# A change to a kernel

A Trainium2 kernel in raw Bass. Each change is traced through the code before it is run; then its result is given, and at the end why.

## The inputs

From the reference program:

~~~python
D_MODEL = 1024
BATCH = 1
SEQ = 256
DEPTH = 2
N_MIXERS = 3
HEAD_DIM = 64
DIFF_HEADS = D_MODEL // (2 * HEAD_DIM)
ATTN_QBLOCK = 128
DIL_HEADS = D_MODEL // HEAD_DIM
DIL_PATTERNS = ((128, 1), (512, 4), (2048, 16))
DIL_QBLOCK = 64
RWKV_HEADS = D_MODEL // HEAD_DIM
DECAY_LORA = 64
AAA_LORA = 64
GATE_LORA = 128
MEM_LEN = 256
XATT_HEADS = 4
D_FF = 2816
CONV_WIDTH = 3
ALPHA = (2 * DEPTH) ** 0.25
BETA = (8 * DEPTH) ** -0.25
LN_EPS = 1e-5
GN_EPS = 64e-5
NEG_INF = -1e30
N_A = len(range(0, DEPTH, N_MIXERS))
N_B = len(range(1, DEPTH, N_MIXERS))
N_C = len(range(2, DEPTH, N_MIXERS))
GRID_W = 64
CTX_LEN = 256
N_MIXERS_2 = 2
EPS = 1e-6
SSD_EXPAND = 2
D_INNER = SSD_EXPAND * D_MODEL
SSD_HEADDIM = 64
SSD_HEADS = D_INNER // SSD_HEADDIM
SSD_GROUPS = 8
SSD_HPG = SSD_HEADS // SSD_GROUPS
SSD_STATE = 128
SSD_CONV_K = 5
SSD_CHUNK = 64
SSD_GN = SSD_GROUPS * SSD_STATE
SSD_CONV_DIM = D_INNER + 2 * SSD_GN
SSD_PROJ_DIM = D_INNER + SSD_CONV_DIM + 2 * SSD_HEADS
def setup_inputs(seed=0):
    out = dict(first_inputs(seed))
    for name, value in second_inputs(seed + 1).items():
        if name != "x":
            out[name + "_2"] = value
    return out
def setup_inputs(seed=0):
    import zlib
    import numpy as np
    out = dict(_drawn_inputs(seed))
    spreads = {}
    factors = {'diff_lambda': 5.956, 'ssd_d_skip_2': 8.0}
    for name, (base, spread) in spreads.items():
        noise = np.random.default_rng([zlib.crc32(name.encode()), seed]).standard_normal(out[name].shape)
        drawn = base * np.exp(spread * noise) if base else spread * noise
        out[name] = jnp.asarray(drawn.astype(out[name].dtype))
    for name, factor in factors.items():
        out[name] = (out[name] * factor).astype(out[name].dtype)
    return out
~~~

## The kernel

This version passes the check below. Parts that the changes do not touch are left out, as marked.

~~~python
import math
from contextlib import ExitStack, contextmanager
import concourse.bass as bass
import numpy as np
from concourse import mybir
F32 = mybir.dt.float32
F32R = mybir.dt.float32r
I32 = mybir.dt.int32
ALU = mybir.AluOpType
ACT = mybir.ActivationFunctionType
AX = mybir.AxisListType
P = 128
D = 1024
T = 256
NT = T // P
KC = D // P
SLAB = 2048
RING = 4
# ... lines 19 to 31 left out
NEG = 1e30
DI = 2048
SH = 32
SG = 8
# ... lines 36 to 61 left out
FIRST = {}
_at = 0
for _name, _n in STAGES:
    FIRST[_name] = _at
# ... lines 66 to 69 left out
PT = {}
# ... lines 71 to 78 left out
ROW = {}
_at = 0
for _name, _n in [("lambda", 256), ("subln", 128), ("dt_bias", 64), ("a_log", 64), ("d_skip", 32)]:
    ROW[_name] = slice(_at, _at + _n)
    _at += _n
NROW = _at
LNROWS = 14
MORE_SEMS = ["in_ctx", "in_wdt", "mod_ready", "n_ready", "abs_ready", "e_ready", "dA_ready",
# ... lines 87 to 93 stand in the diff
        self.n, self.local, self.per, self.i = {}, {}, None, None
    def now(self, key):
        base = self.n.get(key, 0)
        if self.per is None:
            return base
        step = self.per.get(key, 0)
# ... lines 100 to 117 left out
    def took(self, name, k=1):
        return self.up(("took", name), k)
    def own(self, name):
        return self.up(("own", name))
    def filled(self, b):
        return self.up(("bank", b))
    def freed(self, b):
        return self.up(("freed", b))
def build(nc, slabs, x_in, xT_in, memT_in, ctx_in, pt_in, row_in, ln_in, wdt_in, out):
    with ExitStack() as ctx:
        def sb(name, shape, dt=F32):
            return ctx.enter_context(nc.sbuf_tensor(name, shape, dt))
# ... lines 130 to 133 left out
        S = {name: ctx.enter_context(nc.semaphore(name)) for name in SEMS}
        landed = [ctx.enter_context(nc.semaphore(f"slab_landed{s}")) for s in range(RING)]
        full = {r: [ctx.enter_context(nc.semaphore(f"full_{r}{b}")) for b in range(8)]
                for r in ("act", "dve")}
        free = {r: [ctx.enter_context(nc.semaphore(f"free_{r}{b}")) for b in range(8)]
                for r in ("act", "dve")}
        bank = [ctx.enter_context(nc.psum_tensor(f"bank{b}", [P, 512], F32)) for b in range(8)]
# ... lines 141 to 143 left out
        ring = sb("ring", [P, RING, SLAB])
# ... lines 145 to 147 left out
        xT = xt2[:, :, T:2 * T]
        sideT = xt2[:, :, 0:T]
        ident = sb("ident", [P, P])
        dist0 = sb("dist0", [P, 2 * T])
        dist_at = aligned()
        dist = sb("dist", [P, NT, 2 * T])
        tri_at = aligned()
        tri = sb("tri", [P, 4, NT, T])
        lnrow = sb("lnrow", [P, 2, D])
        pt = sb("pt", [P, NPT])
        row = sb("row", [P, NROW])
        small = sb("small", [P, 576])
        mod = sb("mod", [P, 2, 6, 8, 2])
        sc_in = sb("sc_in", [P, KC, 32])
        xlat = sb("xlat", [P, KC, T])
        arena_at = aligned()
        arena = sb("arena", [P, 28672])
        def cut(at, *dims):
            n = int(np.prod(dims))
            assert at + n <= 28672, (at, dims)
            v = arena[:, at:at + n]
            if len(dims) == 2:
                return v.rearrange("p (a b) -> p a b", a=dims[0])
            if len(dims) == 3:
                return v.rearrange("p (a b c) -> p a b c", a=dims[0], b=dims[1])
            return v
# ... lines 174 to 186 left out
        half16 = small[:, 136:152]
# ... lines 188 to 190 left out
        dtn = small[:, 312:568].rearrange("p (t h) -> p t h", t=4)
        epsb = small[:, 568:569]
        sub_col = small[:, 230:231]
        qscale = small[:, 184:192]
        tok_i = small[:, 192:200].bitcast(I32)
        tok_f = small[:, 200:206]
# ... lines 197 to 203 stand in the diff
        sS = xlat.rearrange("p a b -> p (a b)").rearrange("p (s c) -> p s c", s=2)
# ... lines 205 to 224 left out
        def part(name, at, *dims):
            return nc.alloc_sbuf_tensor_at(name, [P, *dims], F32R, offset=at)
        w_lo = part("w_lo", ring_at, RING, SLAB)
        w_hi = part("w_hi", arena_at + 4 * 20480, RING, SLAB)
        x_hi = part("x_hi", arena_at + 4 * 18432, KC, T)
# ... lines 230 to 233 left out
        h_lo = part("h_lo", arena_at + 4 * FC * T, FC, T)
        diff_i = cut(15360, 512).bitcast(I32)
        key_i = cut(15872, T).bitcast(I32)
# ... lines 237 to 244 stand in the diff
        cT = cut(12288, SG, T)
# ... lines 246 to 252 stand in the diff
        cact = cut(25088, 4, 512)
        xw = [cut(25088, 4, T), cut(26112, 4, T), sideT[:, 0:4, :], sideT[:, 4:8, :]]
        ring_y = [sideT[:, 0:2, :], sideT[:, 2:4, :]]
        ring_z = [sideT[:, 4:6, :], sideT[:, 6:8, :]]
# ... lines 257 to 262 left out
        yT_hi = part("yT_hi", arena_at, 16, T)
        yT_lo = part("yT_lo", arena_at + 4 * 18432, 16, T)
# ... lines 265 to 267 left out
        def half_slab(t, c):
# ... lines 269 to 287 stand in the diff
        diag = [cut(at, CONF_K, P) for at in (14336, 20480)]
# ... lines 289 to 297 left out
        def modulation(v, L, layer):
            v.wait_ge(full["dve"][4], L.filled(4))
            bias = pt[:, PT[f"ada_b{layer}"]].unsqueeze(2).to_broadcast([P, 48, 2])
            v.tensor_tensor(mod[:, layer, :, :, :].rearrange("p a c s -> p (a c) s"),
                            bank[4][:, 0:96].rearrange("p (a s) -> p a s", s=2), bias,
                            ALU.add).then_inc(free["dve"][4], 1)
            v.wait_ge(free["dve"][4], L.freed(4))
        def more_pool(pool, L, rstd, ln_rows, lo, los):
            def lo_half(c):
                pool.wait_ge(S["hi_ready"], L.took("hi_ready"))
                pool.tensor_tensor(half_slab(w_lo, c), half_slab(ring, c), half_of(c)[:, :, :].bitcast(F32),
                                   ALU.subtract).then_inc(S["lo_ready"], 1)
            def lo_swo(j):
                s = (FIRST["swo"] + j) % RING
                for h in range(2):
                    c = slice(h * SLAB // 2, (h + 1) * SLAB // 2)
                    pool.wait_ge(S["hi_ready"], L.took("hi_ready"))
                    pool.tensor_tensor(w_lo[:, s, c], ring[:, s, c], w_swo[j % 4][:, c].bitcast(F32),
                                       ALU.subtract).then_inc(S["lo_ready"], 1)
            def bias_load(k):
                pool.dma_start(lnrow[:, 1:2, :], ln_in[:, k:k + 1, :].to_broadcast([P, 1, D])
                               ).then_inc(S["in_ln"], 16)
            for c in range(4):
                lo_half(c)
            rstd()
# ... lines 323 to 330 stand in the diff
                                            (ALU.is_gt, 1), (ALU.is_gt, -1)]):
                pool.affine_select(out=tri[:, m, :, :], in_=tri[:, m, :, :], compare_op=op,
                                   fill=0.0, base=0, pattern=[[-sign * P, NT], [sign, T]],
                                   channel_multiplier=-sign).then_inc(S["consts"], 1)
# ... lines 335 to 343 stand in the diff
            lo("h0", 1)
# ... lines 345 to 371 left out
        def more_vector(v, L, step, network, split_x, by_chunks, norm_stats, norm_scale):
# ... lines 373 to 424 left out
            def rms_var(acc2, width):
                v.tensor_scalar(var2, acc2, 1.0 / width, EPS, ALU.mult, ALU.add) \
                    .then_inc(S["var_ready"], 1)
                v.wait_ge(S["var_ready"], L.own("var_ready"))
# ... lines 429 to 442 left out
            for q in range(4):
# ... lines 444 to 446 left out
                v.tensor_tensor(s_lo[:, ck, 0:T], sideT[:, ck, :], s_hi[:, 0, ck, :].bitcast(F32),
                                ALU.subtract).then_inc(S["c_split"], 1)
# ... lines 449 to 452 left out
            v.wait_ge(S["sq_ready"], L.took("sq_ready"))
# ... lines 454 to 457 left out
            v.wait_ge(S["sq_ready"], L.took("sq_ready"))
# ... lines 459 to 461 left out
            for q in range(4):
                v.wait_ge(free["act"][4 + q], marks["latT"][4 + q])
                ck = slice(2 * q, 2 * q + 2)
                step(v.tensor_copy(s_hi[:, 1, ck, :], xlat[:, ck, :]))
# ... lines 466 to 472 stand in the diff
                u, m, z, z2, s, e = tmp
                v.wait_ge(full["dve"][7], L.filled(7))
                v.tensor_tensor(u, bank[7][:, 0:256].rearrange("p (t h) -> p t h", t=4),
                                row[:, ROW["dt_bias"]].unsqueeze(1).to_broadcast([P, 4, 64]),
                                ALU.add).then_inc(free["dve"][7], 1)
                v.wait_ge(free["dve"][7], L.freed(7))
# ... lines 479 to 499 left out
            def sums_of_time():
                v.wait_ge(full["dve"][5], L.filled(5))
                v.tensor_copy(cumN, bank[5][:, 0:256]).then_inc(free["dve"][5], 1)
                v.wait_ge(free["dve"][5], L.freed(5))
                v.tensor_scalar(nac, cumN[:, 0:128].rearrange("p (t h) -> p t h", t=NT),
# ... lines 505 to 511 stand in the diff
                                     eN[:, 128:256].rearrange("p (t h) -> p t h", t=NT),
# ... lines 513 to 551 left out
            def heads4(ap):
                return ap.rearrange("p t (h e) -> p t h e", h=4)
            for g in range(4):
                states(g)
            for j in range(4):
# ... lines 557 to 562 left out
                ins.then_inc(free["dve"][j], 1)
# ... lines 564 to 598 stand in the diff
                v.wait_ge(S["y_hi"], L.took("y_hi"))
# ... lines 600 to 653 stand in the diff
            network("h0")
# ... lines 655 to 658 left out
            for j in range(KC):
                v.wait_ge(free["act"][j % 4], marks["pw1"][j % 4] + j // 4 + 1)
# ... lines 661 to 734 left out
        def more_scalar(a, L, copy_out, proj_T, proj_N, x_to_T, network, hi):
# ... lines 736 to 760 left out
            def hi_swo(j):
                g = FIRST["swo"] + j
                a.wait_ge(landed[g % RING], 16 * (g // RING + 1))
                for h in range(2):
                    c = slice(h * SLAB // 2, (h + 1) * SLAB // 2)
                    a.activation(w_swo[j % 4][:, c], ring[:, g % RING, c], ACT.Copy) \
                        .then_inc(S["hi_ready"], 1)
            def first_tap(dst, src, j):
                scw, scb = PT["scw"].start + 64 + j, PT["scb"].start + j
                return a.activation(dst, src, ACT.Identity, scale=pt[:, scw:scw + 1],
                                    bias=pt[:, scb:scb + 1])
# ... lines 772 to 774 left out
            for tt in range(NT):
                a.wait_ge(S["x_ready"], marks["x_ready"] + 2 * (tt + 1))
                a.activation(junk[tt], x[:, tt, :], ACT.Square, accum_out=sq[:, 1, tt:tt + 1]) \
                    .then_inc(S["sq_ready"], 1)
# ... lines 779 to 781 left out
            a.activation(expA, row[:, ROW["a_log"]], ACT.Exp).then_inc(S["a_step"], 1)
            for j in range(24 + 2):
                if j == 1:
                    copy_out(7, dtT[:, T:2 * T], bank[7][:, 0:T])
                if j < 24:
                    a.wait_ge(full["act"][j % 4], L.filled(j % 4))
                    first_tap(cpre[:, j % 4, :], bank[j % 4][:, :], j).then_inc(S["pre0_ready"], 1)
                    hi_half(j + 4)
                if j == 3:
                    a.wait_ge(S["abs_ready"], L.took("abs_ready"))
                    a.activation(tmp[5], tmp[4], ACT.Exp, scale=-1.0).then_inc(S["e_ready"], 1)
                if j >= 2:
# ... lines 794 to 801 stand in the diff
                if j == 7:
                    a.wait_ge(S["cum_ready"], L.took("cum_ready"))
# ... lines 804 to 817 stand in the diff
                    part = slice(c * T, (c + 1) * T)
                    first_tap(cpre[:, j, part], bank[j][:, part], 24 + 2 * j + c) \
                        .then_inc(S["pre0_ready" if c else "a_step"], 1)
# ... lines 821 to 823 left out
                a.wait_ge(free["dve"][j], marks["conv"][j] + 7)
                a.activation(cT[:, 2 * j:2 * j + 2, :], cpre[:, j, :].rearrange(
                    "p (c t) -> p c t", c=2), ACT.Silu).then_inc(
                        S["conv_done" if j == 3 else "a_step"], 1)
            for g in range(SG):
# ... lines 829 to 874 stand in the diff
            hi("h0", 1)
            def row_squares(n):
                for tt in range(NT):
                    for h in range(2):
                        c = slice(h * 512, (h + 1) * 512)
                        a.wait_ge(S["res_ready"], L.took("res_ready"))
                        a.activation(xn[n][:, tt, c], x[:, tt, c], ACT.Square, scale=1.0 / 32,
                                     accum_out=sq4[:, 2 * tt + h:2 * tt + h + 1]) \
                            .then_inc(S["sq_ready"], 1)
# ... lines 884 to 930 left out
        def more_tensor(pe, L, free_of, frees, fill, slab, begun, col_T, col_T_split, col_N, rows,
# ... lines 932 to 1024 left out
            for j in range(24 + 2):
# ... lines 1026 to 1034 left out
                if j == 2:
                    pe.wait_ge(S["dt_ready"], L.took("dt_ready"))
# ... lines 1037 to 1043 stand in the diff
                    pe.wait_ge(S["consts"], L.took("consts", 4))
                    for b_ in (5, 6):
                        pe.wait_ge(free_of(b_), frees(b_))
                    for n, (stream, masks) in enumerate([(2, (0, 1)), (0, (3, 2))]):
                        for tt in range(NT):
                            for d, mk in enumerate(masks):
                                at = n * 128 + tt * 64 + 32 * d
                                for st in range(NT):
                                    ins = pe.matmul(bank[5][:, at:at + 32],
                                                    tri[:, mk, st, tt * P:(tt + 1) * P],
# ... lines 1054 to 1062 stand in the diff
                if j >= 2:
                    k = j - 2
# ... lines 1065 to 1071 stand in the diff
            marks["xs"] = mark("act")
            for j in range(4):
# ... lines 1074 to 1078 left out
            for g in range(SG):
# ... lines 1080 to 1082 left out
                for d in range(2):
                    for st in range(NT):
                        ins = pe.matmul(bank[b][:, d * 256:(d + 1) * 256],
                                        bN[:, st, g * P:(g + 1) * P],
                                        xw[g % 4][:, 2 * d + st, :],
                                        start=(st == 0), stop=(st == NT - 1))
                fill(ins, b, "act")
            for b_ in (0, 1, 2, 3, 4, 5, 6, 7):
# ... lines 1091 to 1154 stand in the diff
                s = (FIRST["swo"] + j) % RING
                wh = w_swo[j % 4][:, :].rearrange("p (k c) -> p k c", k=2)
                wl = w_lo[:, s, :].rearrange("p (k c) -> p k c", k=2)
                t = slice(tt * P, (tt + 1) * P)
                for k in ks:
                    sh, sl = yT_hi[:, 2 * j + k, t], yT_lo[:, 2 * j + k, t]
                    first, end = j == 0 and k == 0, j == 7 and k == 1
                    for n, (st, w) in enumerate([(sh, wh), (sh, wl), (sl, wh)]):
                        for h in hs:
# ... lines 1164 to 1166 left out
                            begun(ins, begins and k == ks[0] and n == 0 and h == hs[0])
                            if end and n == 2:
# ... lines 1169 to 1182 stand in the diff
                swo_tile(7, 1, (0, 1), (h,), h == 0)
            to_T(xn[0], between=(0, 5))
            marks["xh0"] = mark("act")
# ... lines 1186 to 1226 left out
        marks = {}
# ... lines 1228 to 1238 left out
            def free_of(b):
                return free[last.get(b, "act")][b]
            def frees(b):
                return L.now((last.get(b, "act"), b))
            def fill(ins, b, first, then=None):
                ins.then_inc(full[first][b], 1)
                last[b] = then or first
                L.up((last[b], b))
# ... lines 1247 to 1250 left out
            def slab(stage, u, i=0):
                g = FIRST[stage] + u
                pe.wait_ge(landed[g % RING], 16 * (g // RING + 1) + i * 16)
                return ring[:, g % RING, :]
            def begun(ins, first, slabs=1):
                if first and slabs:
                    ins.then_inc(S["slab_begun"], slabs)
# ... lines 1258 to 1267 left out
            def col_N(stage, u, b, reader, src, i=0):
                w = slab(stage, u, i).rearrange("p (k c) -> p k c", k=KC)
                pe.wait_ge(free_of(b), frees(b))
                for tt in range(NT):
                    for k in range(KC):
                        ins = pe.matmul(bank[b][:, tt * 256:(tt + 1) * 256],
                                        src[:, k, tt * P:(tt + 1) * P], w[:, k, :],
                                        start=(k == 0), stop=(k == KC - 1))
                        begun(ins, tt == 0 and k == 0)
                fill(ins, b, reader)
# ... lines 1278 to 1779 left out
            def step(ins):
                ins.then_inc(S["v_step"], 1)
                v.wait_ge(S["v_step"], L.own("v_step"))
# ... lines 1783 to 2097 left out
            def copy_out(b, dst, src=None, **kw):
                a.wait_ge(full["act"][b], L.filled(b))
                a.activation(dst, bank[b][:, :] if src is None else src,
                             ACT.Copy if not kw else ACT.Identity, **kw).then_inc(free["act"][b], 1)
                L.freed(b)
# ... lines 2103 to 2401 left out
~~~

## The check

Each version is built for the chip and then run in the instruction-level simulator with its race detector on. The run must end, and the outputs must be finite and agree with the reference within bounds. A version can fail by a data race, a semaphore race, a deadlock, NaN or inf, wrong values, a read of memory that it has not written, or a refusal by the build. The simulator fills memory that was never written with NaN and refuses most reads of bytes that still belong to an earlier tile.

## Change 1, to the kernel above

~~~diff
--- before.py
+++ after.py
@@ -87,7 +87,9 @@
              "cum_ready", "ean_ready", "cact_ready", "conv_done", "xw_ready", "dec_ready",
              "m_ready", "m_used", "v_ready", "row_used", "out_ready", "qscale_ready",
              "sq_ready", "wdt_hi", "wdt_ready", "c_split", "pre0_ready", "dt_ready", "yz_ready",
-             "y_hi", "o_hi", "var_o", "rstd_o", "x_hi", "res_ready"]
+             "y_hi", "o_hi", "var_o", "rstd_o", "x_hi", "res_ready",
+             "ea_ready", "g_off", "h0_used", "y_split", "yy_ready", "ssq_ready",
+             "min_ready"]
 class Ledger:
     def __init__(self, eng, sems):
         self.eng, self.sems = eng, sems
@@ -197,7 +199,7 @@
         sq = small[:, 206:210].rearrange("p (s t) -> p s t", s=2)
         var2 = small[:, 210:212]
         rstd2 = small[:, 212:214]
-        ssum = small[:, 214:230].rearrange("p (t g) -> p t g", t=NT)
+        dcol = small[:, 232:248]
         qT = cut(0, 8, T)
         kT = cut(2048, 8, T)
         vN = cut(4096, NT, D)
@@ -237,8 +239,8 @@
         res_i = cut(16128, T).bitcast(I32)
         far, near = cut(10240, T), cut(10496, T)
         block = ctx.enter_context(nc.Block())
-        xsN = cut(0, 4, DI)
-        xs_ctx, xs_lat = xsN[:, 0:2, :], xsN[:, 2:4, :]
+        xs_ctx = cut(0, NT, DI)
+        xsT = cut(4096, 16, T)
         bN = cut(8192, NT, D)
         xdt = cut(8192, 2, 2, 512)
         bT = cut(10240, SG, T)
@@ -246,7 +248,6 @@
         h0T = cut(14336, SG, 512)
         ctxN = cut(16384, NT, D)
         junk = [cut(at, D) for at in (10240, 11264, 12288)]
-        junk_y = cut(18432, 16, T)
         dtT = cut(22528, 512)
         xn2 = cut(23040, NT, D)
         cpre = cut(23040, 4, 512)
@@ -269,19 +270,21 @@
             s = (FIRST["sxb"] + c // 2) % RING
             return t[:, s, :].rearrange("p (k c) -> p k c", k=KC)[:, :, (c % 2) * P:(c % 2 + 1) * P]
         seg = cut(22528, 2, 768)
-        mT = cut(24064, 2, 768)
+        mT = [cut(24064, 768), cut(24832, 768), lnrow[:, 1, 0:768],
+              tri[:, 2:4, :, :].rearrange("p a b c -> p (a b c)")[:, 0:768]]
+        cea = [xT[:, 2 * i:2 * i + 2, :] for i in range(4)]
+        ea = [dist[:, i, :].rearrange("p (d t) -> p d t", d=2) for i in range(2)]
+        ssq = dist0[:, :]
         gT = cut(25600, 2, 768)
-        t1 = dist[:, 0, :]
-        t2 = dist[:, 1, :]
         dA = cut(27136, 4, 64)
         cumN = cut(27392, 256)
         eN = cut(27648, 256)
         nac = cut(27904, NT, 64)
-        acT = cut(28032, 256)
+        acT = part("acT", arena_at + 4 * 28032, T)
         expA = cut(28288, 64)
         wend = cut(28352, NT, 64)
         tmp = [cut(20480 + 256 * i, 4, 64) for i in range(6)]
-        pair_sum = cut(28480, 64)
+        pair_sum = part("pair_sum", arena_at + 4 * 28480, 64)
         sq4 = small[:, 206:210]
         uraw = cut(0, 8, 512)
         uT = cut(4096, KC, T)
@@ -323,8 +326,6 @@
             rstd()
             rstd(second=True)
             rstd(second=True)
-            pool.wait_ge(S["x_ready"], L.took("x_ready", 2 * NT))
-            bias_load(12)
             pool.memset(tri[:, :, :, :], 1.0).then_inc(S["g_step"], 1)
             pool.wait_ge(S["g_step"], L.own("g_step"))
             for m, (op, sign) in enumerate([(ALU.is_ge, 1), (ALU.is_ge, -1),
@@ -335,9 +336,26 @@
                 pool.wait_ge(S["consts"], L.own("consts"))
             for c in range(4, 32):
                 lo_half(c)
-            for j in range(6):
+            pool.memset(ssq, 0.0).then_inc(S["g_step"], 1)
+            pool.wait_ge(S["g_step"], L.own("g_step"))
+            def add_squares(g):
+                pool.wait_ge(S["yy_ready"], g + 1)
+                pool.tensor_tensor(ssq.rearrange("p (c t) -> p c t", c=2),
+                                   ssq.rearrange("p (c t) -> p c t", c=2), ring_z[g % 2], ALU.add) \
+                    .then_inc(S["ssq_ready"], 1)
+                pool.wait_ge(S["ssq_ready"], L.own("ssq_ready"))
+            for g in range(6):
+                add_squares(g)
+            lo_swo(0)
+            add_squares(6)
+            for j in range(1, 4):
                 lo_swo(j)
+            add_squares(7)
+            lo_swo(4)
+            lo_swo(5)
             rstd(second=True)
+            pool.wait_ge(S["x_ready"], L.took("x_ready", 2 * NT))
+            bias_load(12)
             lo_swo(6)
             lo_swo(7)
             lo("h0", 0)
@@ -466,7 +484,11 @@
                 v.tensor_tensor(s_lo[:, ck, T:2 * T], xlat[:, ck, :], s_hi[:, 1, ck, :].bitcast(F32),
                                 ALU.subtract).then_inc(S["x_split"], 1)
                 v.wait_ge(S["x_split"], L.own("x_split"))
-            v.tensor_tensor(pair_sum, ident[:, 0:64], ident[:, 64:128], ALU.add) \
+            skip = row[:, ROW["d_skip"]].rearrange("p (k s) -> p s k", s=2)
+            for h in range(2):
+                half_of_rows = slice(h * 64, (h + 1) * 64)
+                step(v.tensor_copy(dcol[half_of_rows, :], skip[half_of_rows, h, :]))
+            v.tensor_tensor(pair_sum[:, :], ident[:, 0:64], ident[:, 64:128], ALU.add) \
                 .then_inc(S["dt_ready"], 1)
             v.wait_ge(S["dt_ready"], L.own("dt_ready"))
             def steps_of_time():
@@ -505,7 +527,9 @@
                                 -1.0, None, ALU.mult).then_inc(S["cum_ready"], 1)
                 v.wait_ge(S["cum_ready"], L.own("cum_ready"))
                 v.wait_ge(full["dve"][6], L.filled(6))
-                v.tensor_copy(acT[0:64, :], bank[6][0:64, 0:T]).then_inc(free["dve"][6], 1)
+                step(v.tensor_copy(acT[:, :], bank[6][:, 0:T]))
+                v.tensor_tensor(acT[64:128, :], bank[6][64:128, 0:T], acT[64:128, :].bitcast(F32),
+                                ALU.subtract).then_inc(free["dve"][6], 1)
                 v.wait_ge(free["dve"][6], L.freed(6))
                 v.wait_ge(S["ean_ready"], L.took("ean_ready"))
                 step(v.tensor_tensor(wend, dtn[:, 0:2, :],
@@ -564,35 +588,65 @@
                 v.wait_ge(free["dve"][j], L.freed(j))
             for g in range(4, SG):
                 states(g)
-            step(v.tensor_scalar(tri[:, 0:2, :, :], tri[:, 0:2, :, :], 1.0, NEG, ALU.subtract,
-                                 ALU.mult))
             v.wait_ge(S["conv_done"], L.took("conv_done"))
+            def inputs_of(g):
+                v.wait_ge(full["dve"][6], L.filled(6))
+                for d in range(2):
+                    w = dtn[:, 2:4, 32 * d + 4 * g:32 * d + 4 * g + 4].unsqueeze(3) \
+                        .to_broadcast([P, NT, 4, 64])
+                    ins = v.tensor_tensor(
+                        xdt[:, g % 2, d, :].rearrange("p (t h e) -> p t h e", t=NT, h=4),
+                        bank[6][:, :].rearrange("p (t h e) -> p t h e", t=NT, h=4), w, ALU.mult)
+                    if d == 0:
+                        step(ins)
+                ins.then_inc(free["dve"][6], 1)
+                v.wait_ge(free["dve"][6], L.freed(6))
+            def masked_scores(g):
+                v.wait_ge(S["g_off"], L.took("g_off"))
+                for d in range(2):
+                    ins = v.tensor_tensor(
+                        gT[:, g % 2, 384 * d:384 * (d + 1)].rearrange("p (a b) -> p a b", a=3)[:, 0:3:2, :],
+                        bank[2][:, :].rearrange("p (a b) -> p a b", a=4)[:, 0:4:3, :],
+                        tri[:, d, 0, 0:P].unsqueeze(1).to_broadcast([P, 2, P]), ALU.mult)
+                    if d == 0:
+                        step(ins)
+                L.filled(2)
+                ins.then_inc(free["dve"][2], 1)
+                v.wait_ge(free["dve"][2], L.freed(2))
+            def bounded(q):
+                b = q % 2
+                v.wait_ge(full["dve"][b], L.filled(b))
+                own_sum = cumN[:, 0:128].rearrange("p (t d h) -> p d t h", t=NT, d=2)[:, :, :, q:q + 1]
+                v.tensor_tensor(seg[:, b, :].rearrange("p (d a c) -> p d a c", d=2, a=3)[:, :, 0:3:2, :],
+                                bank[b][:, :].rearrange("p (d a c) -> p d a c", d=2, a=2),
+                                own_sum.to_broadcast([P, 2, NT, P]), ALU.min) \
+                    .then_inc(S["min_ready"], 1)
+                v.wait_ge(S["min_ready"], L.own("min_ready"))
+            def head(q):
+                g = q // 4
+                if q % 4 == 0 and g:
+                    v.wait_ge(S["m_used"], g)
+                v.wait_ge(S["ea_ready"], L.took("ea_ready"))
+                step(v.tensor_tensor(cea[q % 4], ea[q % 2],
+                                     cT[:, g, :].unsqueeze(1).to_broadcast([P, 2, T]), ALU.mult))
+                v.wait_ge(free["act"][q % 2], marks["heads_act"][q % 2] + q // 2 + 1)
+                v.tensor_tensor(mT[q % 4], seg[:, q % 2, :], gT[:, g % 2, :], ALU.mult) \
+                    .then_inc(S["m_ready"], 1)
+                v.wait_ge(S["m_ready"], L.own("m_ready"))
             def combine(g):
-                c4 = slice(g * 256, (g + 1) * 256)
-                y = ring_y[g % 2]
-                ea = eN[:, 0:128].rearrange("p (t h) -> p t h", t=NT)
-                for d, t in ((0, t1), (1, t2)):
-                    b = 5 + d
-                    v.wait_ge(full["dve"][b], L.filled(b))
-                    w = ea[:, :, 32 * d + 4 * g:32 * d + 4 * g + 4].unsqueeze(3) \
-                        .to_broadcast([P, NT, 4, 64])
-                    v.tensor_tensor(
-                t.rearrange("p (t h e) -> p t h e", t=NT, h=4),
-                bank[b][:, :].rearrange("p (t h e) -> p t h e", t=NT, h=4), w,
-                ALU.mult).then_inc(free["dve"][b], 1)
-                    v.wait_ge(free["dve"][b], L.freed(b))
-                step(v.tensor_tensor(t1, t1, t2, ALU.add))
-                v.wait_ge(full["dve"][4], L.filled(4))
-                v.tensor_tensor(y, bank[4][:, :].rearrange("p (t c) -> p t c", t=NT),
-                                t1.rearrange("p (t c) -> p t c", t=NT), ALU.add) \
-                                    .then_inc(free["dve"][4], 1)
-                v.wait_ge(free["dve"][4], L.freed(4))
-                w = row[:, ROW["d_skip"]][:, 4 * g:4 * g + 4].unsqueeze(1).unsqueeze(3) \
-                    .to_broadcast([P, NT, 4, 64])
-                step(v.tensor_tensor(t2.rearrange("p (t h e) -> p t h e", t=NT, h=4),
-                                     heads4(xs_lat[:, :, c4]), w, ALU.mult))
-                step(v.tensor_tensor(y, y, t2.rearrange("p (t c) -> p t c", t=NT), ALU.add))
-                v.wait_ge(free["act"][3], marks["heads_act"][3] + g + 1)
+                b, y = 4 + g % 2, ring_y[g % 2]
+                v.wait_ge(full["dve"][b], L.filled(b))
+                for c in range(2):
+                    ins = v.scalar_tensor_tensor(out=y[:, c, :], in0=xsT[:, 2 * g + c, :],
+                                                 scalar=dcol[:, 2 * g + c:2 * g + c + 1],
+                                                 in1=bank[b][:, c * T:(c + 1) * T],
+                                                 op0=ALU.mult, op1=ALU.add)
+                    if c == 0:
+                        step(ins)
+                ins.then_inc(free["dve"][b], 1)
+                v.wait_ge(free["dve"][b], L.freed(b))
+                zb = (3, 7)[g % 2]
+                v.wait_ge(free["act"][zb], marks["heads_act"][zb] + g // 2 + 1)
                 v.tensor_tensor(y, y, ring_z[g % 2], ALU.mult).then_inc(S["yz_ready"], 1)
                 v.wait_ge(S["yz_ready"], L.own("yz_ready"))
             def split_y(g):
@@ -600,54 +654,35 @@
                 snw = PT["snw"].start + 2 * g
                 for c in range(2):
                     ins = v.scalar_tensor_tensor(
-                        out=yT_lo[:, 2 * g + c, :], in0=bank[7][:, c * T:(c + 1) * T],
+                        out=yT_lo[:, 2 * g + c, :], in0=ring_y[g % 2][:, c, :],
                         scalar=pt[:, snw + c:snw + c + 1], in1=yT_hi[:, 2 * g + c, :].bitcast(F32),
                         op0=ALU.mult, op1=ALU.subtract)
                     if c == 0:
                         step(ins)
-                ins.then_inc(free["dve"][7], 1)
-                v.wait_ge(free["dve"][7], L.freed(7))
-            blocks = [(0, 0, 0, T, 0), (0, 1, P, T, 256), (1, 0, 0, P, 384), (1, 1, 0, T, 512)]
-            for q in range(SH + 2):
+                ins.then_inc(S["y_split"], 1)
+                v.wait_ge(S["y_split"], L.own("y_split"))
+            inputs_of(0)
+            masked_scores(0)
+            for q in range(SH + 5):
                 g, j = q // 4, q % 4
                 if q < SH:
-                    b = q % 2
-                    v.wait_ge(full["dve"][b], L.filled(b))
-                    for n, (d, st, lo, hi, at) in enumerate(blocks):
-                        ins = v.scalar_tensor_tensor(
-                            out=seg[:, q % 2, at:at + hi - lo],
-                            in0=bank[b][:, d * T + lo:d * T + hi],
-                            scalar=nac[:, st, 32 * d + q:32 * d + q + 1],
-                            in1=tri[:, d, st, lo:hi], op0=ALU.add, op1=ALU.min)
-                        if n < 3:
-                            step(ins)
-                        else:
-                            ins.then_inc(free["dve"][b], 1)
-                            v.wait_ge(free["dve"][b], L.freed(b))
-                    if j == 0:
-                        for d in range(2):
-                            w = dtn[:, 2:4, 32 * d + q:32 * d + q + 4].unsqueeze(3) \
-                                .to_broadcast([P, NT, 4, 64])
-                            step(v.tensor_tensor(
-                                xdt[:, g % 2, d, :].rearrange("p (t h e) -> p t h e", t=NT, h=4),
-                                heads4(xs_lat[:, :, g * 256:(g + 1) * 256]), w, ALU.mult))
+                    bounded(q)
                 if 1 <= q <= SH:
-                    k = q - 1
-                    v.wait_ge(S["dec_ready"], L.took("dec_ready"))
-                    if k == SH - 1:
-                        v.wait_ge(S["m_used"], L.took("m_used"))
-                    v.wait_ge(free["act"][2], marks["heads_act"][2] + k // 4 + 1)
-                    v.tensor_tensor(mT[:, k % 2, :], seg[:, k % 2, :],
-                                    gT[:, (k // 4) % 2, :], ALU.mult).then_inc(S["m_ready"], 1)
-                    v.wait_ge(S["m_ready"], L.own("m_ready"))
-                if q % 4 == 1 and q > 1:
-                    if g >= 2:
-                        split_y(g - 2)
-                    combine(g - 1)
-            split_y(SG - 1)
-            v.wait_ge(S["sq_ready"], L.took("sq_ready", SG))
-            step(v.tensor_reduce(var2, ssum, AX.X, ALU.add))
-            rms_var(var2, DI)
+                    head(q - 1)
+                if j == 0 and g >= 2:
+                    split_y(g - 2)
+                if j == 2:
+                    if g >= 1:
+                        combine(g - 1)
+                    if g + 1 < SG:
+                        inputs_of(g + 1)
+                if j == 3 and g + 1 < SG:
+                    masked_scores(g + 1)
+            v.wait_ge(full["dve"][6], L.filled(6))
+            v.tensor_scalar(sq[:, 0, :], bank[6][:, 0:NT], -2.0, None, ALU.mult) \
+                .then_inc(free["dve"][6], 1)
+            v.wait_ge(free["dve"][6], L.freed(6))
+            rms_var(sq[:, 0, :], DI)
             v.wait_ge(S["rstd_ready"], L.took("rstd_ready"))
             gains(0, 4, "nf0")
             residual(0, lambda tt: rms_tile(tt, xn[0]), by_row=rstd2)
@@ -794,8 +829,8 @@
                     k = j - 2
                     b = 4 + k % 4
                     if k < 16:
-                        copy_out(b, xsN[:, :, k * P:(k + 1) * P],
-                                 bank[b][:, :].rearrange("p (n c) -> p n c", n=4))
+                        copy_out(b, xs_ctx[:, :, k * P:(k + 1) * P],
+                                 bank[b][:, 0:256].rearrange("p (n c) -> p n c", n=2))
                     else:
                         copy_out(b, bN[:, :, (k - 16) * P:(k - 15) * P],
                                  bank[b][:, 0:256].rearrange("p (n c) -> p n c", n=2))
@@ -804,14 +839,10 @@
                     a.activation(eN, cumN, ACT.Exp).then_inc(S["ean_ready"], 1)
                 if j < 24:
                     a.wait_ge(free["dve"][j % 4], marks["conv"][j % 4] + j // 4 + 1)
-                    if j < 16:
-                        a.activation(cact[:, j % 4, :], cpre[:, j % 4, :], ACT.Silu) \
-                            .then_inc(S["cact_ready"], 1)
-                    else:
-                        a.activation(bT[:, j - 16, :], cpre[:, j % 4, T:2 * T], ACT.Silu) \
-                            .then_inc(S["a_step"], 1)
-                        a.activation(cact[:, j % 4, 0:T], cpre[:, j % 4, 0:T], ACT.Silu) \
-                            .then_inc(S["cact_ready"], 1)
+                    a.activation(cact[:, j % 4, 0:T], cpre[:, j % 4, 0:T], ACT.Silu) \
+                        .then_inc(S["cact_ready"], 1)
+                    a.activation(xsT[:, j, :] if j < 16 else bT[:, j - 16, :],
+                                 cpre[:, j % 4, T:2 * T], ACT.Silu).then_inc(S["a_step"], 1)
             for j in range(4):
                 a.wait_ge(full["act"][j], L.filled(j))
                 for c in range(2):
@@ -829,46 +860,62 @@
                 copy_out(4 + g % 4, h0T[:, g, :])
             def turned(g):
                 a.wait_ge(S["yz_ready"], L.took("yz_ready"))
-                for tt in range(NT):
-                    ins = a.activation(junk_y[:, 2 * g + tt, :], ring_y[g % 2][:, tt, :],
-                                       ACT.Square, accum_out=ssum[:, tt, g:g + 1])
-                    ins.then_inc(S["sq_ready" if tt else "a_step"], 1)
+                a.activation(ring_z[g % 2], ring_y[g % 2], ACT.Square).then_inc(S["yy_ready"], 1)
                 snw = PT["snw"].start + 2 * g
-                a.wait_ge(full["act"][7], L.filled(7))
                 for c in range(2):
-                    a.activation(yT_hi[:, 2 * g + c, :], bank[7][:, c * T:(c + 1) * T], ACT.Copy,
+                    a.activation(yT_hi[:, 2 * g + c, :], ring_y[g % 2][:, c, :], ACT.Copy,
                                  scale=pt[:, snw + c:snw + c + 1]) \
                         .then_inc(S["y_hi" if c else "a_step"], 1)
-            for q in range(SH):
-                g = q // 4
-                a.wait_ge(free["dve"][q % 2], marks["heads2"][q % 2] + q // 2 + 1)
-                a.activation(seg[:, q % 2, :], seg[:, q % 2, :], ACT.Exp) \
-                    .then_inc(S["dec_ready"], 1)
-                if q % 4 == 0:
-                    a.wait_ge(full["act"][2], L.filled(2))
-                    for n, (c0, c1, at) in enumerate([(0, 256, 0), (384, 512, 256), (0, 128, 384),
-                                                      (256, 512, 512)]):
-                        ins = a.activation(gT[:, g % 2, at:at + c1 - c0], bank[2][:, c0:c1],
-                                           ACT.Copy)
-                        if n == 3:
-                            ins.then_inc(free["act"][2], 1)
-                            L.freed(2)
-                        else:
-                            ins.then_inc(S["a_step"], 1)
-                if q % 4 == 1:
-                    a.wait_ge(full["act"][3], L.filled(3))
-                    a.activation(ring_z[g % 2],
-                                 bank[3][:, :].rearrange("p (t c) -> p t c", t=NT),
-                                 ACT.Silu).then_inc(free["act"][3], 1)
-                    L.freed(3)
-                if q % 4 == 3 and g >= 1:
+            def across_scores(g):
+                a.wait_ge(full["act"][2], L.filled(2))
+                a.activation(gT[:, g % 2, :].rearrange("p (a b) -> p a b", a=6)[:, 1:5:3, :],
+                             bank[2][:, P:3 * P].rearrange("p (a b) -> p a b", a=2), ACT.Copy) \
+                    .then_inc(S["g_off"], 1)
+            def gate_of(g):
+                zb = (3, 7)[g % 2]
+                a.wait_ge(full["act"][zb], L.filled(zb))
+                if g >= 2:
+                    a.wait_ge(S["ssq_ready"], g - 1)
+                a.activation(ring_z[g % 2], bank[zb][:, :].rearrange("p (c t) -> p c t", c=2),
+                             ACT.Silu).then_inc(free["act"][zb], 1)
+                L.freed(zb)
+            def decays(q):
+                b = q % 2
+                a.wait_ge(S["min_ready"], L.took("min_ready"))
+                if q >= 2:
+                    a.wait_ge(S["m_ready"], q - 1)
+                L.filled(b)
+                a.activation(ea[b], bank[b][:, :].rearrange("p (d t) -> p d t", d=2), ACT.Exp) \
+                    .then_inc(S["ea_ready"], 1)
+                for n, (d, st, at) in enumerate([(0, 0, 0), (0, 1, 256), (1, 0, 384), (1, 1, 640),
+                                                 (0, 0, 128), (1, 1, 512)]):
+                    part = seg[:, b, at:at + P]
+                    src = part if n < 4 else bank[b][:, (P, T)[d]:(P, T)[d] + P]
+                    ins = a.activation(part, src, ACT.Exp, bias=nac[:, st, 32 * d + q:32 * d + q + 1])
+                    if n == 5:
+                        ins.then_inc(free["act"][b], 1)
+                        L.freed(b)
+                    else:
+                        ins.then_inc(S["a_step"], 1)
+            across_scores(0)
+            for q in range(SH + 4):
+                g, j = q // 4, q % 4
+                if q < SH:
+                    decays(q)
+                if j == 3 and g + 1 < SG:
+                    across_scores(g + 1)
+                if j == 0 and g >= 1:
+                    gate_of(g - 1)
+                if j == 3 and g >= 1:
                     turned(g - 1)
-                if q == SH - 2:
+                if q == SH - 4:
                     hi_swo(0)
-            a.wait_ge(free["dve"][6], marks["inter"])
-            for j in range(1, 4):
-                hi_swo(j)
-            turned(SG - 1)
+                if q == SH:
+                    a.wait_ge(S["m_ready"], SH)
+                    hi_swo(1)
+                    a.wait_ge(S["h0_used"], 1)
+                    hi_swo(2)
+                    hi_swo(3)
             for j in range(4, 8):
                 hi_swo(j)
             hi("h0", 0)
@@ -1037,7 +1084,7 @@
                     pe.wait_ge(free_of(7), frees(7))
                     for t in range(4):
                         ins = pe.matmul(bank[7][:, t * 64:(t + 1) * 64], dtT[:, t * P:(t + 1) * P],
-                                        pair_sum, start=True, stop=True)
+                                        pair_sum[:, :].bitcast(F32), start=True, stop=True)
                     fill(ins, 7, "dve")
                 if j == 6:
                     pe.wait_ge(S["dA_ready"], L.took("dA_ready"))
@@ -1054,9 +1101,10 @@
                                                     dA[:, stream + st, 32 * d:32 * d + 32],
                                                     start=(st == 0), stop=(st == NT - 1))
                     fill(ins, 5, "dve")
-                    for d in range(2):
+                    for r in range(4):
+                        d = r % 2
                         for st in range(NT):
-                            ins = pe.matmul(bank[6][32 * d:32 * d + 32, 0:T],
+                            ins = pe.matmul(bank[6][32 * r:32 * r + 32, 0:T],
                                             dA[:, 2 + st, 32 * d:32 * d + 32], tri[:, d, st, :],
                                             start=(st == 0), stop=(st == NT - 1))
                     fill(ins, 6, "dve")
@@ -1065,7 +1113,7 @@
                     b = 4 + k % 4
                     pe.wait_ge(S["cact_ready"], L.took("cact_ready"))
                     pe.wait_ge(free_of(b), frees(b))
-                    for n in range(4 if k < 16 else 2):
+                    for n in range(2):
                         ins = pe.transpose(bank[b][:, n * P:(n + 1) * P],
                                            cact[:, k % 4, n * P:(n + 1) * P], ident[:, :])
                     fill(ins, b, "act")
@@ -1091,64 +1139,77 @@
                 pe.wait_ge(free_of(b_), frees(b_))
             pe.wait_ge(S["conv_done"], L.took("conv_done"))
             marks["heads2"], marks["heads_act"] = mark("dve"), mark("act")
-            def turn_y(g):
-                pe.wait_ge(S["yz_ready"], L.took("yz_ready"))
-                pe.wait_ge(free_of(7), frees(7))
-                for c in range(2):
-                    for tt in range(NT):
-                        ins = pe.transpose(bank[7][:, c * T + tt * P:c * T + (tt + 1) * P],
-                                           ring_y[g % 2][:, tt, c * P:(c + 1) * P], ident[:, :])
-                fill(ins, 7, "act", "dve")
-            for q in range(SH + 2):
+            def sums(q):
+                b = q % 2
+                pe.wait_ge(free_of(b), frees(b))
+                for d in range(2):
+                    r = 32 * d + q
+                    ins = pe.matmul(bank[b][:, d * T:(d + 1) * T],
+                                    pair_sum[:, r:r + 1].to_broadcast([P, P]), acT[:, :],
+                                    start=True, stop=True)
+                fill(ins, b, "dve", "act")
+            def gate_part(g, j):
+                zb, ch = (3, 7)[g % 2], j // 2
+                w = ring[:, (FIRST["sz"] + g) % RING, :].rearrange("p (k c) -> p k c", k=KC)
+                if j == 0:
+                    slab("sz", g)
+                    pe.wait_ge(free_of(zb), frees(zb))
+                for k in range(4 * (j % 2), 4 * (j % 2) + 4):
+                    ins = pe.matmul(bank[zb][:, ch * T:(ch + 1) * T], w[:, k, ch * P:(ch + 1) * P],
+                                    xlat[:, k, :], start=(k == 0), stop=(k == KC - 1))
+                    begun(ins, j == 0 and k == 0)
+                if j == 3:
+                    fill(ins, zb, "act")
+            def tokens_of(g):
+                pe.wait_ge(free_of(6), frees(6))
+                for tt in range(NT):
+                    for c in range(2):
+                        ins = pe.transpose(bank[6][:, tt * T + c * P:tt * T + (c + 1) * P],
+                                           xsT[:, 2 * g + c, tt * P:(tt + 1) * P], ident[:, :])
+                fill(ins, 6, "dve")
+            def scores_of(g):
+                pe.wait_ge(free_of(2), frees(2))
+                for st in range(NT):
+                    ins = pe.matmul(bank[2][:, st * T:(st + 1) * T],
+                                    bT[:, g, st * P:(st + 1) * P], cT[:, g, :],
+                                    start=True, stop=True)
+                fill(ins, 2, "act", "dve")
+            def two_heads(r):
+                g, c = r // 2, r % 2
+                b = 4 + g % 2
+                if c == 0:
+                    pe.wait_ge(free_of(b), frees(b))
+                pe.wait_ge(S["m_ready"], L.took("m_ready", 2))
+                for n, (d, st, lo, hi_, at) in enumerate([(0, None, 0, T, 0), (1, None, 0, T, 0),
+                                                          (0, 0, 0, T, 0), (1, 1, 0, T, 512),
+                                                          (0, 1, P, T, 256), (1, 0, 0, P, 384)]):
+                    for p in range(2):
+                        h = 2 * c + p
+                        e = h * 64 + (d if st is None else st) * 256
+                        ins = pe.matmul(bank[b][p * 64:(p + 1) * 64, c * T + lo:c * T + hi_],
+                                        h0T[:, g, e:e + 64] if st is None else
+                                        xdt[:, g % 2, d, e:e + 64],
+                                        cea[h][:, d, :] if st is None else
+                                        mT[h][:, at:at + hi_ - lo],
+                                        start=(n == 0), stop=(n == 5))
+                    if n == 1 and r == SH // 2 - 1:
+                        ins.then_inc(S["h0_used"], 1)
+                if c == 0:
+                    ins.then_inc(S["m_used"], 1)
+                else:
+                    fill(ins, b, "dve")
+            tokens_of(0)
+            scores_of(0)
+            for q in range(SH):
                 g, j = q // 4, q % 4
-                if q < SH:
-                    b = q % 2
-                    pe.wait_ge(free_of(b), frees(b))
-                    for d in range(2):
-                        r = 32 * d + q
-                        ins = pe.matmul(bank[b][:, d * T:(d + 1) * T],
-                                        ident[0:64, r:r + 1].to_broadcast([64, P]), acT[0:64, :],
-                                        start=True, stop=True)
-                    fill(ins, b, "dve")
-                    if j == 0:
-                        pe.wait_ge(free_of(2), frees(2))
-                        for st in range(NT):
-                            ins = pe.matmul(bank[2][:, st * T:(st + 1) * T],
-                                            bT[:, g, st * P:(st + 1) * P], cT[:, g, :],
-                                            start=True, stop=True)
-                        fill(ins, 2, "act")
-                    if j == 1:
-                        col_N("sz", g, 3, "act", xlat)
-                    if j == 3 and g >= 1:
-                        turn_y(g - 1)
-                if q >= 2:
-                    k = q - 2
-                    h, p = k % 4, k % 2
-                    pe.wait_ge(S["m_ready"], L.took("m_ready"))
-                    if h == 0:
-                        pe.wait_ge(free_of(4), frees(4))
-                    m = mT[:, p, :]
-                    for tt, parts in enumerate([[(0, 0, 0), (1, 0, 384), (1, 1, 512)],
-                                                [(0, 0, 128), (0, 1, 256), (1, 1, 640)]]):
-                        for n, (d, st, at) in enumerate(parts):
-                            xa = st * 256 + h * 64
-                            ins = pe.matmul(bank[4][:, tt * 256 + h * 64:tt * 256 + (h + 1) * 64],
-                                            m[:, at:at + P], xdt[:, (k // 4) % 2, d, xa:xa + 64],
-                                            start=(n == 0), stop=(n == 2))
-                    if h == 3:
-                        fill(ins, 4, "dve")
-                    elif k == SH - 3:
-                        ins.then_inc(S["m_used"], 1)
-                    if h == 0:
-                        for d in range(2):
-                            pe.wait_ge(free_of(5 + d), frees(5 + d))
-                            for tt in range(NT):
-                                ins = pe.matmul(bank[5 + d][:, tt * 256:(tt + 1) * 256],
-                                                cT[:, k // 4, tt * P:(tt + 1) * P],
-                                                h0T[:, k // 4, d * 256:(d + 1) * 256],
-                                                start=True, stop=True)
-                            fill(ins, 5 + d, "dve")
-            marks["inter"] = mark("dve")[6]
+                sums(q)
+                gate_part(g, j)
+                if j == 1 and g + 1 < SG:
+                    tokens_of(g + 1)
+                if j == 2 and g + 1 < SG:
+                    scores_of(g + 1)
+                if q % 2 and q >= 3:
+                    two_heads((q - 3) // 2)
             for b_ in (0, 1, 2, 3):
                 pe.wait_ge(free_of(b_), frees(b_))
             def swo_tile(j, tt, ks, hs, begins):
@@ -1169,14 +1230,24 @@
                                 fill(ins, 2 * tt + h, "dve")
             for j in range(6):
                 if j == 1:
-                    turn_y(SG - 1)
+                    two_heads(SH // 2 - 1)
+                if j == 5:
+                    pe.wait_ge(free_of(6), frees(6))
+                    pe.wait_ge(S["ssq_ready"], SG)
+                    for tt in range(NT):
+                        for c in range(2):
+                            ins = pe.matmul(bank[6][:, tt:tt + 1],
+                                            ssq[:, c * T + tt * P:c * T + (tt + 1) * P],
+                                            half16[:, 0:1], start=(c == 0), stop=(c == 1))
+                    fill(ins, 6, "dve")
                 pe.wait_ge(S["lo_ready"], L.took("lo_ready", 2))
+                pe.wait_ge(S["y_split"], L.took("y_split"))
                 for k in range(2):
                     for tt in range(NT):
                         swo_tile(j, tt, (k,), (0, 1), k == 0 and tt == 0)
-            pe.wait_ge(free_of(7), frees(7))
             for j in (6, 7):
                 pe.wait_ge(S["lo_ready"], L.took("lo_ready", 2))
+                pe.wait_ge(S["y_split"], L.took("y_split"))
                 swo_tile(j, 0, (0, 1), (0, 1), j == 6)
             swo_tile(6, 1, (0, 1), (0, 1), False)
             for h in range(2):
~~~

### Trace

1. Hunks in order.
- Semaphores `ea_ready` to `min_ready` are added.
- `ssum` goes and `dcol` = small[:,232:248] comes.
- `xsN` splits into `xs_ctx` (0..4096) and `xsT` (4096..8192). `junk_y` goes.
- `mT` becomes four buffers (two in the arena, one in `lnrow`, one in `tri[:,2:4]`). `cea` sits in `xT`, `ea` in `dist`, `ssq` in `dist0`. `acT` and `pair_sum` become F32R views.
- Pool: `bias_load(12)` moves late, and `add_squares` is threaded between the `lo_swo` calls.
- Vector: `dcol`, a hi/lo `acT`, and new `inputs_of`, `masked_scores`, `bounded`, `head`, `combine`, `split_y`.
- Scalar: `xsT` writes, `across_scores`, `gate_of`, `decays`, `turned`, moved `hi_swo`.
- Tensor: bank 6 gets 128 rows; `sums` (0/1), `gate_part` (3/7), `tokens_of` (6), `scores_of` (2), `two_heads` (4/5), a sum of squares in bank 6.

2. `acT` values. Rows 32r of bank 6 with `d = r % 2` hold the sums twice. The copy rounds all 128 rows, then rows 64..127 become bank minus rounded. Column r of `pair_sum` has ones at rows r and r+64, so `sums` adds high and low. Outputs start at 0/32/64/96. Both matmul operands are F32R, and the older use bitcasts to F32. The subtraction has one PSUM input. Closed.

3. Scores. Bank 2 blocks are (s0,t0),(s0,t1),(s1,t0),(s1,t1). `[0:4:3]` takes the diagonals into gT offsets 0,256 for d=0 and 384,640 for d=1. Scalar's `[:, 1:5:3, :]` takes blocks 1 and 4, offsets 128 and 512, from bank columns 128..384. `tri[:, d, 0, 0:P]` is a 0/1 triangle, correct for both diagonal blocks. Vector waits `g_off` before touching bank 2, so there is no collision.

4. Decays. `bounded` writes seg 0,256,384,640 as min(cum_t, cum_s). Scalar exponentiates those with bias `nac`, and takes 128 and 512 straight from bank columns 128..256 and 256..384. The clamped half gives 1 and is masked by gT. Both engines read bank b, but `min_ready` orders them.

5. Reuse of seg, ea, gT. `decays(q)` waits `m_ready` >= q-1, so head(q-2) has read seg and ea. For q=2 this is 1, from vector's trip 1. `across_scores(g+1)` at q=4g+3 follows m_ready 4g+2, past head 4g-1, so gT is free.

6. mT and cea. Head 4g waits `m_used` >= g, from the even `two_heads(2g-2)`, freeing slots 0 and 1. Slots 2 and 3 are written after `combine(g-1)`, at trip 4g+2, has waited for the fill of `two_heads(2g-1)`. The same combine protects `xdt[(g+1)%2]` before `inputs_of(g+1)`. The late `bias_load(12)` into the `lnrow` slot comes after `add_squares(7)`, which follows the last `two_heads`. Ordered.

7. `two_heads` accumulation. p=0 uses partitions 0..63 and p=1 64..127, so each start clears different quadrants. The c=1 start clears bits of finished columns only, as the Trainium skill's PSUM page describes (bits, not data). The six terms match the mT offsets 0,512,256,384.

8. Gate, y and norm. Channels now lie on partitions; `dcol` rows 0..63 hold even heads and 64..127 odd ones, matching `xsT` chunk 2g+c. `gate_of(g)` waits `ssq_ready` >= g-1, so the old square in `ring_z` was added. `split_y(g)` at trip 4g+8 precedes `combine(g+2)`. The sum times `half16` times -2 is right if `half16` holds -0.5; its fill is left out.

9. Could the tail form a cycle? PE runs swo tile 0 (needs `lo_swo(0)`, after `add_squares(5)`; `hi_swo(0)` is at q=28), then `two_heads(15)`, which raises `h0_used`. Scalar at q=32 waits m_ready 32, then h0_used, then reaches `turned(7)` at q=35. Vector makes `combine(7)` at 34 and `split_y(7)` at 36. Slab swo 3 needs swo 0 begun, which happened. At j=5 PE waits `ssq_ready` 8, reachable. No cycle here.

10. Bank counters. `fill` does `ins.then_inc(full[first][b], 1)`: only the first reader's full semaphore rises. `filled(b)` is `self.up(("bank", b))`, an engine's count of such fills. Bank 2 is filled with `"act", "dve"`, so full["dve"][2] does not rise. Yet `masked_scores` on vector calls a bare `L.filled(2)`, eight times in all. Likewise banks 0/1 are filled with first "dve", and `decays` on scalar calls a bare `L.filled(b)`, sixteen times per bank.

11. Is that bare call needed? The removed `split_y` was the second reader of bank 7, also filled `"act", "dve"`: it waited `y_hi`, raised free["dve"][7] and called only `L.freed(7)`. That shows the count belongs to the engine's own full semaphore, and a second reader leaves it alone. The body of `up` is left out, but with a plain count vector's number for bank 2 is eight ahead after the heads.

12. Who waits next? `swo_tile` ends with `fill(ins, 2 * tt + h, "dve")`, so bank 2 (tt=1, h=0) goes to vector in `residual(0, ...)`. That body is left out; every printed wait on a full semaphore has the form `wait_ge(full[...][b], L.filled(b))`. If full["dve"][2] stood at n, the swo fill makes it n+1 while the wait asks n+9. No one supplies eight more, because PE's later use of bank 2 needs this read. Scalar's next full wait on bank 0 or 1 would ask sixteen too many.

13. Remaining places. The tri memset no longer sits behind the explicit `x_ready` wait, but the second-form `rstd` calls follow squares of x that wait `x_ready`. `w_swo` places and `small` columns 232..248 are partly in omitted lines. Nothing printed contradicts them.

14. Weighing. The arithmetic, layouts and buffer reuse trace clean, and no race was found before the output projection. The bare `L.filled` calls in second readers put vector's and scalar's bank counts ahead of semaphores that never rose. The first later wait on those banks should never be met, on every schedule. The doubt is the unseen body of `up` and of `residual`. The forecast is a hang around the residual after the projection.

Verdict before the run: it deadlocks (chance of passing: 40 in 100).

### Result

The version deadlocked.

~~~text
DeadlockException: Deadlock detected!
simulate(): machine quiescent with 30 timeline(s) still parked — deadlock:
  core 0 I-11812: parked on SemWait { wait: SyncWait { sync_type: semaphore, id: 114, ant_name: Some("var_ready"), wait_mode: sem_ge_imm, wait_value: Some(18), wait_reg: None }, receive_overhead_ns: 35 }
  core 0 I-14664: parked on SemWait { wait: SyncWait { sync_type: semaphore, id: 188, ant_name: Some("full_dve2"), wait_mode: sem_ge_imm, wait_value: Some(23), wait_reg: None }, receive_overhead_ns: 7 }
  core 0 I-17046: parked on SemWait { wait: SyncWait { sync_type: semaphore, id: 166, ant_name: Some("res_ready"), wait_mode: sem_ge_imm, wait_value: Some(3), wait_reg: None }, receive_overhead_ns: 8 }
  core 0 I-549: parked on SemWait { wait: SyncWait { sync_type: semaphore, id: 103, ant_name: Some("slab_begun"), wait_mode: sem_ge_imm, wait_value: Some(235), wait_reg: None }, receive_overhead_ns: 0 }
[cut]
~~~

## Trying a fix

Steps 10 to 12 found this: vector is parked on `full_dve2` >= 23, eight above the 15 that the fills supply, one per `masked_scores`. The repair drops its bare `L.filled(2)` and the same slip in `decays`, `L.filled(b)`, sixteen per bank 0 and 1.

~~~diff
--- before.py
+++ after.py
@@ -611,5 +611,4 @@
                     if d == 0:
                         step(ins)
-                L.filled(2)
                 ins.then_inc(free["dve"][2], 1)
                 v.wait_ge(free["dve"][2], L.freed(2))
@@ -885,5 +884,4 @@
                 if q >= 2:
                     a.wait_ge(S["m_ready"], q - 1)
-                L.filled(b)
                 a.activation(ea[b], bank[b][:, :].rearrange("p (d t) -> p d t", d=2), ACT.Exp) \
                     .then_inc(S["ea_ready"], 1)
~~~

Each engine's count on banks 0, 1 and 2 now rises only where `fill` raises its own full semaphore, so the residual's wait on bank 2 and scalar's later waits on banks 0 and 1 can be met. Ordering is unchanged: `g_off` and `min_ready` still precede the second reads. No space is added. The remaining risk is a fault after the residual that the deadlock hid, such as a wrong norm scale or a race in left-out lines. A pass is likely. Chance of passing: 85 in 100.

The patched version passed the check.

The pass confirms the two deletions together; the patched version was not run on a chip. The patch cures the miscount: every wait and increment of the change stays, no order is added, and nothing is given up. The deletion in `decays` was not run alone, so it is supported by the count of fills but not proven by a run. That the parked wait stands in `residual` rests on left-out lines.

## Why change 1 failed

The rule comes from the code: `fill` runs `ins.then_inc(full[first][b], 1)`, so a second reader must leave its own count of fills alone. Before the change, `split_y` did so: it waited on `y_hi` and called only `L.freed(7)`. A chip would hang too, because no instruction supplies the missing increments; the Trainium skill's page on hangs lists unsatisfiable semaphore waits as a cause.

The trace in hindsight. The forecast of a deadlock was right, and steps 10 to 12 decided it. Step 11 guessed the left-out body of `up` and step 12 the left-out `residual`; both results support them. Step 9's "Slab swo 3 needs swo 0 begun" rests on left-out load code, and steps 8 and 13 left `half16`, `w_swo` and the `small` columns open. The patched version keeps all of these, so they raise nothing in this check. The scalar surplus of step 12 is a second miscount by the printed code, and the patched version does not have it; no run showed it alone.

To carry over. When a change gives a PSUM bank a second reader that is ordered by another semaphore, check that this reader's ledger count advances only for fills that raise its own full semaphore, then follow the count to that engine's next wait on the bank.
